# Semaphore waits in the attention loop on TensorE and in the expert write-back on VectorE are reduced

A Trainium2 kernel in raw Bass, reviewed for correctness before it was run.

## The reference

~~~python
import jax, jax.numpy as jnp
from jax import lax
import numpy as np
D_MODEL = 1024
BATCH = 1
SEQ = 128
DEPTH = 1
DEC_BATCH = 1
DEC_SEQ = 1024
PAST_LEN = 256
GRID_W = 64
A_HEADS = 4
A_HEAD_DIM = 64
A_WIDTH = A_HEADS * A_HEAD_DIM
CHUNK = 128
POOL_WINDOWS = (2, 4, 8, 16)
POOL_GROUP = 64
B_WIDTH = len(POOL_WINDOWS) * POOL_GROUP
C_HEADS = 8
QK_NOPE = 64
QK_ROPE = 32
V_DIM = 64
Q_LORA = 384
KV_LORA = 256
C_WIDTH = C_HEADS * V_DIM
MIX_WIDTH = A_WIDTH + B_WIDTH + C_WIDTH
ROPE_AXIS = QK_ROPE // 2
ROPE_THETA = 10000.0
Q_BLOCK = 128
ATTN_SCALE = (QK_NOPE + QK_ROPE) ** -0.5
OFF_U = 0
OFF_V = OFF_U + A_WIDTH
OFF_P = OFF_V + A_WIDTH
OFF_CQ = OFF_P + B_WIDTH
OFF_CKV = OFF_CQ + Q_LORA
OFF_KR = OFF_CKV + KV_LORA
PROJ_COLS = OFF_KR + QK_ROPE
N_EXPERTS = 16
EXPERT_FF = 1024
EC_CAPACITY = 2
NORM_EPS = 1e-6
kernel_name = "hybrid_diffusion_ec_mla_step"
def rmsnorm(x, g):
    xf = x.astype(jnp.float32)
    y = xf * lax.rsqrt(jnp.mean(xf * xf, axis=-1, keepdims=True) + NORM_EPS)
    return y.astype(x.dtype) * g
def axial_rope_tables(n, dtype):
    rows = n // GRID_W
    row = jnp.repeat(jnp.arange(rows), GRID_W).astype(jnp.float32)
    col = jnp.broadcast_to(jnp.arange(GRID_W), (rows, GRID_W)).reshape(-1).astype(jnp.float32)
    inv = 1.0 / (ROPE_THETA ** (jnp.arange(0, ROPE_AXIS, 2, dtype=jnp.float32) / ROPE_AXIS))
    ang_r = row[:, None] * inv[None, :]
    ang_c = col[:, None] * inv[None, :]
    return (jnp.cos(ang_r).astype(dtype), jnp.sin(ang_r).astype(dtype),
            jnp.cos(ang_c).astype(dtype), jnp.sin(ang_c).astype(dtype))
def rotate(x, cos, sin):
    h = ROPE_AXIS // 2
    x1, x2 = x[..., :h], x[..., h:]
    return jnp.concatenate([x1 * cos - x2 * sin, x1 * sin + x2 * cos], axis=-1)
def axial_rope(x, tabs):
    cos_r, sin_r, cos_c, sin_c = tabs
    return jnp.concatenate([rotate(x[..., :ROPE_AXIS], cos_r, sin_r),
                            rotate(x[..., ROPE_AXIS:], cos_c, sin_c)], axis=-1)
def chunk_mlp(u, v, w_s, b_s):
    b, n, _ = u.shape
    nc = n // CHUNK
    vc = v.reshape(b, nc, CHUNK, A_HEADS, A_HEAD_DIM)
    s = jnp.einsum('hpq,bcqhd->bcphd', w_s, vc) + b_s.T[:, :, None]
    return u * s.reshape(b, n, A_WIDTH)
def multiscale_pool(p, w_pool, pool_scale):
    b, n, _ = p.shape
    pf = p.astype(jnp.float32)
    cs = jnp.concatenate([jnp.zeros((b, 1, B_WIDTH), jnp.float32), jnp.cumsum(pf, axis=1)], axis=1)
    t = jnp.arange(n)
    outs = []
    for g, w in enumerate(POOL_WINDOWS):
        sl = slice(g * POOL_GROUP, (g + 1) * POOL_GROUP)
        left = w // 2
        right = w - 1 - left
        lo = jnp.clip(t - left, 0, n)
        hi = jnp.clip(t + right + 1, 0, n)
        seg = cs[..., sl]
        mean = (seg[:, hi] - seg[:, lo]) / (hi - lo).astype(jnp.float32)[None, :, None]
        diff = (mean - pf[..., sl]).astype(p.dtype)
        outs.append(jnp.einsum('bnc,cd->bnd', diff, w_pool[g]))
    return jnp.concatenate(outs, axis=-1) * pool_scale
def attention(q, k, v):
    b, nq, h, dq = q.shape
    nb = nq // Q_BLOCK
    qb = q.reshape(b, nb, Q_BLOCK, h, dq).transpose(1, 0, 2, 3, 4)
    def block(qi):
        s = jnp.einsum('bqhd,bkhd->bhqk', qi, k).astype(jnp.float32) * ATTN_SCALE
        pr = jax.nn.softmax(s, axis=-1).astype(v.dtype)
        return jnp.einsum('bhqk,bkhd->bqhd', pr, v)
    o = lax.map(block, qb)
    return o.transpose(1, 0, 2, 3, 4).reshape(b, nq, h * v.shape[-1])
def mla_keys_values(ckv, krope, w_kvb_l):
    b, m, _ = ckv.shape
    kv = jnp.einsum('bmr,rf->bmf', ckv, w_kvb_l).reshape(b, m, C_HEADS, QK_NOPE + V_DIM)
    k_nope, v = kv[..., :QK_NOPE], kv[..., QK_NOPE:]
    k = jnp.concatenate([k_nope, jnp.broadcast_to(krope[:, :, None, :], (b, m, C_HEADS, QK_ROPE))], axis=-1)
    return k, v
def ec_ffn(h, w_router, w1, w3, w2):
    b, n, d = h.shape
    cap = EC_CAPACITY * n // N_EXPERTS
    logits = jnp.einsum('bnd,de->bne', h, w_router).astype(jnp.float32)
    aff = jax.nn.softmax(logits, axis=-1).transpose(0, 2, 1)
    gate, idx = lax.top_k(aff, cap)
    xs = jax.vmap(lambda hb, ib: hb[ib])(h, idx)
    hid = jax.nn.silu(jnp.einsum('becd,edf->becf', xs, w1)) * jnp.einsum('becd,edf->becf', xs, w3)
    y = jnp.einsum('becf,efd->becd', hid, w2) * gate[..., None].astype(h.dtype)
    return jax.vmap(lambda ib, yb: jnp.zeros((n, d), yb.dtype).at[ib.reshape(-1)].add(yb.reshape(-1, d)))(idx, y)
def mixing(h, P, l, ctx):
    b, n, _ = h.shape
    proj = jnp.einsum('bnd,df->bnf', h, P['w_in'][l])
    u = jax.nn.gelu(proj[..., OFF_U:OFF_V])
    va = jax.nn.gelu(proj[..., OFF_V:OFF_P])
    pin = proj[..., OFF_P:OFF_CQ]
    c_q = proj[..., OFF_CQ:OFF_CKV]
    c_kv = proj[..., OFF_CKV:OFF_KR]
    k_rope = proj[..., OFF_KR:PROJ_COLS]
    out_a = chunk_mlp(u, va, P['w_s'][l], P['b_s'][l])
    out_b = multiscale_pool(pin, P['w_pool'][l], P['pool_scale'][l])
    q = jnp.einsum('bnr,rf->bnf', rmsnorm(c_q, P['q_norm_g'][l]), P['w_qb'][l])
    q = q.reshape(b, n, C_HEADS, QK_NOPE + QK_ROPE)
    ckv = rmsnorm(c_kv, P['kv_norm_g'][l])
    if ctx is None:
        all_ckv, all_krope = ckv, k_rope
    else:
        ctx_ckv, ctx_krope = ctx
        tabs = axial_rope_tables(n, h.dtype)
        q_tabs = tuple(t[:, None, :] for t in tabs)
        q = jnp.concatenate([q[..., :QK_NOPE], axial_rope(q[..., QK_NOPE:], q_tabs)], axis=-1)
        all_ckv = jnp.concatenate([ctx_ckv, ckv], axis=1)
        all_krope = jnp.concatenate([ctx_krope, axial_rope(k_rope, tabs)], axis=1)
    k, v = mla_keys_values(all_ckv, all_krope, P['w_kvb'][l])
    out_c = attention(q, k, v)
    mixed = jnp.concatenate([out_a, out_b, out_c], axis=-1)
    return jnp.einsum('bnm,md->bnd', mixed, P['w_out'][l]), ckv, k_rope
def trunk_layer(x, cond, P, l, ctx=None):
    mod = jnp.einsum('bd,df->bf', jax.nn.silu(cond), P['w_ada'][l]) + P['b_ada'][l]
    sh1, sc1, g1, sh2, sc2, g2 = jnp.split(mod[:, None, :], 6, axis=-1)
    h = rmsnorm(x, P['norm1_g'][l]) * (1 + sc1) + sh1
    mix, ckv, krope = mixing(h, P, l, ctx)
    x = x + g1 * mix
    h = rmsnorm(x, P['norm2_g'][l]) * (1 + sc2) + sh2
    x = x + g2 * ec_ffn(h, P['w_router'][l], P['w_e1'][l], P['w_e3'][l], P['w_e2'][l])
    return x, ckv, krope
def setup_inputs(seed: int = 0) -> dict:
    key = jax.random.key(seed)
    ks = jax.random.split(key, 26)
    f32 = jnp.float32
    def nrm(k, shape, scale):
        return jax.random.normal(k, shape, f32) * scale
    return {
        "x_prompt": nrm(ks[0], (BATCH, SEQ, D_MODEL), 1.0),
        "x_sample": nrm(ks[1], (DEC_BATCH, DEC_SEQ, D_MODEL), 1.0),
        "cache_ckv": nrm(ks[2], (DEC_BATCH, DEPTH, PAST_LEN, KV_LORA), 1.0),
        "cache_krope": nrm(ks[3], (DEC_BATCH, DEPTH, PAST_LEN, QK_ROPE), 1.0),
        "c": nrm(ks[4], (DEC_BATCH, D_MODEL), 1.0),
        "c_ctx": nrm(ks[5], (D_MODEL,), 1.0),
        "w_ada": nrm(ks[6], (DEPTH, D_MODEL, 6 * D_MODEL), 0.5 * D_MODEL ** -0.5),
        "b_ada": nrm(ks[7], (DEPTH, 6 * D_MODEL), 0.01),
        "norm1_g": 1.0 + nrm(ks[8], (DEPTH, D_MODEL), 0.05),
        "norm2_g": 1.0 + nrm(ks[9], (DEPTH, D_MODEL), 0.05),
        "w_in": nrm(ks[10], (DEPTH, D_MODEL, PROJ_COLS), D_MODEL ** -0.5),
        "w_s": nrm(ks[11], (DEPTH, A_HEADS, CHUNK, CHUNK), CHUNK ** -0.5),
        "b_s": 1.0 + nrm(ks[12], (DEPTH, A_HEADS, CHUNK), 0.1),
        "w_pool": nrm(ks[13], (DEPTH, len(POOL_WINDOWS), POOL_GROUP, POOL_GROUP), POOL_GROUP ** -0.5),
        "pool_scale": 1.0 + nrm(ks[14], (DEPTH, B_WIDTH), 0.1),
        "q_norm_g": 1.0 + nrm(ks[15], (DEPTH, Q_LORA), 0.05),
        "w_qb": nrm(ks[16], (DEPTH, Q_LORA, C_HEADS * (QK_NOPE + QK_ROPE)), Q_LORA ** -0.5),
        "kv_norm_g": 1.0 + nrm(ks[17], (DEPTH, KV_LORA), 0.05),
        "w_kvb": nrm(ks[18], (DEPTH, KV_LORA, C_HEADS * (QK_NOPE + V_DIM)), KV_LORA ** -0.5),
        "w_out": nrm(ks[19], (DEPTH, MIX_WIDTH, D_MODEL), MIX_WIDTH ** -0.5),
        "w_router": nrm(ks[20], (DEPTH, D_MODEL, N_EXPERTS), D_MODEL ** -0.5),
        "w_e1": nrm(ks[21], (DEPTH, N_EXPERTS, D_MODEL, EXPERT_FF), D_MODEL ** -0.5),
        "w_e3": nrm(ks[22], (DEPTH, N_EXPERTS, D_MODEL, EXPERT_FF), D_MODEL ** -0.5),
        "w_e2": nrm(ks[23], (DEPTH, N_EXPERTS, EXPERT_FF, D_MODEL), EXPERT_FF ** -0.5),
        "final_norm_g": 1.0 + nrm(ks[24], (D_MODEL,), 0.05),
    }
def reference(x_prompt, x_sample, cache_ckv, cache_krope, c, c_ctx, w_ada, b_ada, norm1_g, norm2_g,
              w_in, w_s, b_s, w_pool, pool_scale, q_norm_g, w_qb, kv_norm_g, w_kvb, w_out,
              w_router, w_e1, w_e3, w_e2, final_norm_g):
    P = {'w_ada': w_ada, 'b_ada': b_ada, 'norm1_g': norm1_g, 'norm2_g': norm2_g, 'w_in': w_in,
         'w_s': w_s, 'b_s': b_s, 'w_pool': w_pool, 'pool_scale': pool_scale, 'q_norm_g': q_norm_g,
         'w_qb': w_qb, 'kv_norm_g': kv_norm_g, 'w_kvb': w_kvb, 'w_out': w_out, 'w_router': w_router,
         'w_e1': w_e1, 'w_e3': w_e3, 'w_e2': w_e2}
    cond_ctx = c_ctx[None, :]
    xp = x_prompt
    ckvs = []
    kropes = []
    for l in range(DEPTH):
        xp, ckv_l, krope_l = trunk_layer(xp, cond_ctx, P, l)
        ckvs.append(ckv_l)
        kropes.append(krope_l)
    y_prompt = rmsnorm(xp, final_norm_g)
    new_ckv = jnp.stack(ckvs, axis=1)
    new_krope = jnp.stack(kropes, axis=1)
    xs = x_sample
    for l in range(DEPTH):
        xs, _, _ = trunk_layer(xs, c, P, l, ctx=(cache_ckv[:, l], cache_krope[:, l]))
    y_sample = rmsnorm(xs, final_norm_g)
    return (y_prompt, y_sample, new_ckv, new_krope)
_drawn_inputs = setup_inputs
def setup_inputs(seed=0):
    import zlib
    import numpy as np
    out = dict(_drawn_inputs(seed))
    spreads = {}
    factors = {'cache_ckv': 8.0,
     'cache_krope': 8.0,
     'b_ada': 4.416,
     'norm2_g': 5.258,
     'b_s': 4.629,
     'pool_scale': 4.017,
     'q_norm_g': 8.0}
    for name, (base, spread) in spreads.items():
        noise = np.random.default_rng([zlib.crc32(name.encode()), seed]).standard_normal(out[name].shape)
        drawn = base * np.exp(spread * noise) if base else spread * noise
        out[name] = __import__('jax').numpy.asarray(drawn.astype(out[name].dtype))
    for name, factor in factors.items():
        out[name] = (out[name] * factor).astype(out[name].dtype)
    return out
~~~

## The kernel before

This version passed the check below.

Parts that the change does not touch are left out, as marked.

~~~python
from contextlib import ExitStack
import numpy as np
import concourse.bass as bass
from concourse import mybir
ALU = mybir.AluOpType
ACT = mybir.ActivationFunctionType
F32 = mybir.dt.float32
U32 = mybir.dt.uint32
AX_X = mybir.AxisListType.X
P = 128
D = 1024
KD = D // P
NS, NPR = 1024, 128
T = NS + NPR
NT = T // P
GROUPS = [(0, 512), (512, 512), (1024, 128)]
GTILES = [range(0, 4), range(4, 8), range(8, 9)]
PAST = 256
KEYS = NS + PAST
ALLK = KEYS + NPR
HEADS, NOPE, ROPE, VD = 8, 64, 32, 64
QK = NOPE + ROPE
QL, KVL = 384, 256
SCALE = float(QK) ** -0.5
OFF_V, OFF_P, OFF_CQ, OFF_CKV, OFF_KR, COLS = 256, 512, 768, 1152, 1408, 1440
NE, FF = 16, 1024
CAPS, CAPP = 2 * NS // NE, 2 * NPR // NE
CAP = CAPS + CAPP
EPS = 1e-6
PAD = 8
FLAT = NS + NPR + 4 * PAD
FLAT_AT = [PAD, PAD + 512, NS + 3 * PAD]
RING = 6
# ... lines 34 to 79 left out
def build(nc, x_prompt, x_sample, cache_ckv, cache_krope, c, c_ctx, w_ada, b_ada, norm1_g, norm2_g,
# ... lines 81 to 83 left out
    JOBS = plan_jobs()
    NUM = {j[:-1]: n for n, j in enumerate(JOBS)}
    OUT = [sum(j[-1] == JOBS[n][-1] for j in JOBS[:n + 1]) for n in range(len(JOBS))]
    ctx = ExitStack()
    with ctx:
        def sb(name, shape, dt=F32):
            return ctx.enter_context(nc.sbuf_tensor(name, shape, dt))
        def sem(name):
            return ctx.enter_context(nc.semaphore(name))
        ps = ctx.enter_context(nc.psum_tensor("ps", [P, 8, 512], F32))
# ... lines 94 to 187 left out
        x2_dram = nc.dram_tensor("x2_rows", [T, D], F32, kind="Internal").ap()
        xn_dram = nc.dram_tensor("xn_rows", [T, D], F32, kind="Internal").ap()
# ... lines 190 to 209 left out
        proj_mm, q_out, k_out, v_out = sem("proj_mm"), sem("q_out"), sem("k_out"), sem("v_out")
        s_mm, max_ok, neg_ok, exp_ok, rec_ok, norm_ok = (sem(s) for s in (
            "s_mm", "max_ok", "neg_ok", "exp_ok", "rec_ok", "norm_ok"))
        t_mm, t_out_a, t_out_d, pv_mm, pv_out = (sem(s) for s in ("t_mm", "t_out_a", "t_out_d", "pv_mm", "pv_out"))
        xa_in = [sem(f"xa_in{s}") for s in range(2)]
        x2_st = [sem(f"x2_st{s}") for s in range(2)]
# ... lines 216 to 365 left out
        def _(pe):
# ... lines 367 to 372 left out
            for n, job in enumerate(JOBS):
# ... lines 374 to 400 left out
                elif kind == "g1":
                    cnd, hf = job[1], job[2]
                    row = 32 * hf + cnd
                    mm = pe.matmul(o, ident[:, row:row + 1].to_broadcast([P, P]), mod_rows,
                                   start=True, stop=True)
                elif kind == "h":
                    g, k = job[1], job[2]
                    if k == 0:
                        pe.wait_ge(xn_ok, GTILES[g][-1] + 1)
                    for a, t in enumerate(GTILES[g]):
                        mm = pe.transpose(o[:, a * P:(a + 1) * P], x_sb[:, t, k * P:(k + 1) * P], ident)
                elif kind == "va":
                    t = job[1]
                    if t == 0:
                        pe.wait_ge(w_in_in, 16)
                        evicted(pe, NUM[("h", 2, KD - 1)])
                        evicted(pe, NUM[("h", 2, KD - 2)])
                    for k in range(KD):
                        mm = pe.matmul(o[:, 0:256], hT[:, k, t * P:(t + 1) * P], w_in_sb[:, k, OFF_V:OFF_P],
                                       start=(k == 0), stop=(k == KD - 1))
                elif kind == "u":
                    mm = project(n, 0, job[1], job[2])
                elif kind == "pin":
                    mm = project(n, OFF_P, job[1], job[2])
                elif kind == "ckv":
                    mm = project(n, OFF_CKV, job[1], job[2])
                elif kind == "cq":
                    mm = project(n, OFF_CQ, job[1], job[2])
                elif kind in ("sskv", "ssq"):
                    g = job[1]
                    gn = GROUPS[g][1]
                    parts = 2 if kind == "sskv" else 3
                    base = (2 * g if kind == "sskv" else 6 + 3 * g)
                    for m in range(parts):
                        pe.wait_ge(sq_ok, base + m + 1)
                        mm = pe.matmul(o[:, 0:gn], ones, sq[:, (base + m) % 2, 0:gn],
                                       start=(m == 0), stop=(m == parts - 1))
                        if m < parts - 1:
                            mm.then_inc(raw_used, 1)
                elif kind == "kr":
                    g0, gn = GROUPS[job[1]]
                    pe.wait_ge(wrot_ok, 1)
                    for k in range(KD):
                        for q in range(4):
                            w_k = w_rot[:, k, :] if q < 2 else w_in_sb[:, k, OFF_KR:COLS]
                            mm = pe.matmul(o[32 * q:32 * q + 32, 0:gn], w_k, hT[:, k, g0:g0 + gn],
                                           start=(k == 0), stop=(k == KD - 1))
                elif kind == "gate":
                    m, g = job[1], job[2]
                    if (m, g) == (0, 0):
                        evicted(pe, NUM[("w_s",)])
                        evicted(pe, NUM[("va", NT - 1)])
                    for a, t in enumerate(GTILES[g]):
                        for j in range(2):
                            h = 2 * m + j
                            mm = pe.matmul(o[64 * j:64 * j + 64, a * P:(a + 1) * P], va[:, t, h * 64:(h + 1) * 64],
                                           wsT[:, h, :], start=True, stop=True)
                elif kind == "pool":
                    m, g = job[1], job[2]
                    pe.wait_ge(wpool_in, 16 * 4)
                    pe.wait_ge(diff_ok, 2)
                    gn, at = GROUPS[g][1], FLAT_AT[g]
                    mm = pe.matmul(o[:, 0:gn], w_pool_sb[:, m, :], win_sum[2 * m][:, at:at + gn],
                                   start=True, stop=True)
                elif kind == "cache_c":
                    pe.wait_ge(cache_in, 16 * 6)
                    for k in range(2):
                        for s in range(2):
                            mm = pe.transpose(o[:, (2 * k + s) * P:(2 * k + s + 1) * P],
                                              cache_c[:, s, k * P:(k + 1) * P], ident)
                elif kind == "cache_r":
                    for s in range(2):
                        mm = pe.transpose(o[:, s * P:(s + 1) * P], cache_r[:, s, :], ident)
                elif kind == "new":
                    evicted(pe, NUM[("sskv", 2)])
                    for k in range(2):
                        pe.transpose(o[:, k * P:(k + 1) * P], ckvT[:, k, KEYS:ALLK], ident)
                    evicted(pe, NUM[("kr", 2)])
                    mm = pe.transpose(o[:, KVL:KVL + NOPE], kT[64:128, 0, KEYS:ALLK], ident[64:128, 64:128])
                if kind != "ada":
                    mm.then_inc(job_mm, 1)
            last = len(JOBS) - 1
            for n in range(last - 7, last + 1):
                evicted(pe, n)
            with pe.Fori(0, 4) as i:
                pe.wait_ge(wq_ok, i + 1)
                pe.wait_ge(exp_ok, i * 18)
                for j in range(2):
                    for g, (g0, gn) in enumerate(GROUPS):
                        for k in range(3):
                            mm = pe.matmul(bank[3 * j + g][:, 0:gn], wq[:, k, j, :], cqT[:, k, g0:g0 + gn],
                                           start=(k == 0), stop=(k == 2))
                        mm.then_inc(proj_mm, 1)
                pe.wait_ge(wkv_in, i * 64 + 64)
                for g, (k0, kn) in enumerate(((0, 512), (512, 512), (1024, 384))):
                    pe.wait_ge(q_out, i * 6 + g + 1)
                    for k in range(2):
                        mm = pe.matmul(bank[g][:, 0:kn], wkv[:, k, 0, :], ckvT[:, k, k0:k0 + kn],
                                       start=(k == 0), stop=(k == 1))
                    mm.then_inc(proj_mm, 1)
                for g, tiles in enumerate((range(0, 4), range(4, 8), range(8, 11))):
                    pe.wait_ge(q_out, i * 6 + 3 + g + 1)
                    for a, kt in enumerate(tiles):
                        for k in range(2):
                            mm = pe.matmul(bank[3 + g][:, a * P:(a + 1) * P], ckvT[:, k, kt * P:(kt + 1) * P], wkv[:, k, 1, :],
                                           start=(k == 0), stop=(k == 1))
                    mm.then_inc(proj_mm, 1)
                def score(n, ch):
                    t, j = divmod(n, 2)
                    slot = 3 * (n % 2)
                    q = qT[:, j, t * P:(t + 1) * P]
                    if ch == 0:
                        if n == 0:
                            pe.wait_ge(k_out, i * 3 + 3)
                            pe.wait_ge(q_out, i * 6 + 6)
                        if n == 1:
                            pe.wait_ge(v_out, i * 3 + 3)
                        if n >= 2:
                            pe.wait_ge(exp_ok, i * 18 + n - 1)
                    if t < NT - 1:
                        k0, kn = ((0, 512), (512, 512), (1024, 256))[ch]
                    else:
                        k0, kn = KEYS, NPR
                    mm = pe.matmul(bank[slot + ch][:, 0:kn], q, kT[:, j, k0:k0 + kn], start=True, stop=True)
                    if ch == 2 or t == NT - 1:
                        mm.then_inc(s_mm, 1)
                def turn(n, ch):
                    t = n // 2
                    if ch == 0:
                        pe.wait_ge(norm_ok, i * 18 + n + 1)
                        if n <= 16:
                            pe.wait_ge(t_out_d, i * 16 + n) if n > 0 else pe.wait_ge(t_out_a, i * 34)
                        else:
                            pe.wait_ge(t_out_a, i * 34 + 33)
                    else:
                        pe.wait_ge(t_out_a, i * 34 + 2 * n + ch)
                    tiles = (4, 4, 2)[ch] if t < NT - 1 else 1
                    for a in range(tiles):
                        kt = 4 * ch + a
                        mm = pe.transpose(bank[6][:, a * P:(a + 1) * P], prob[n % 2][:, kt * P:(kt + 1) * P], ident)
                    mm.then_inc(t_mm, 1)
                def weigh(t):
                    if t < NT - 1:
                        pe.wait_ge(t_out_a, i * 34 + 4 * t + 4)
                        pe.wait_ge(t_out_d, i * 16 + 2 * t + 2)
                        tiles = range(10)
                    else:
                        pe.wait_ge(t_out_a, i * 34 + 34)
                        tiles = range(10, 11)
                    pe.wait_ge(pv_out, i * NT + t)
                    for kt in tiles:
                        for j in range(2):
                            src = kt if t < NT - 1 else 0
                            mm = pe.matmul(bank[7][64 * j:64 * j + 64, 0:P], v_sb[:, kt, 64 * j:64 * j + 64],
                                           probT[:, 2 * (t % 2) + j, src * P:(src + 1) * P],
                                           start=(kt == tiles[0]), stop=(kt == tiles[-1]))
                    mm.then_inc(pv_mm, 1)
                units = 2 * NT
                for n in range(units + 3):
                    chunks = 3 if n < 16 else 1
                    turned = 0 <= n - 2 < units
                    if n < units:
                        score(n, 0)
                    if turned:
                        turn(n - 2, 0)
                    if n % 2 == 0 and n >= 4:
                        weigh((n - 4) // 2)
                    for ch in (1, 2):
                        if n < units and ch < chunks:
                            score(n, ch)
                        if turned and n - 2 < 16:
                            turn(n - 2, ch)
            pe.wait_ge(w_out_in, 16)
            pe.wait_ge(exp_ok, 72)
            pe.wait_ge(pv_out, 4 * NT)
            evicted(pe, NUM[("pool", 1, 2)])
            def h2_turn(t):
                pe.wait_ge(x2n_ok, t + 1)
                for hf in range(2):
                    if t >= 1:
                        pe.wait_ge(h2_out_d if hf else h2_out_a, t)
                    for a in range(4):
                        kk = 4 * hf + a
                        mm = pe.transpose(bank[4 + hf][:, a * P:(a + 1) * P], x2n[t % 2][:, kk * P:(kk + 1) * P], ident)
                    mm.then_inc(h2_mm, 1)
            def logits(g):
                g0, gn = GROUPS[g]
                pe.wait_ge(h2_out_a, GTILES[g][-1] + 1)
                pe.wait_ge(h2_out_d, GTILES[g][-1] + 1)
                if g:
                    pe.wait_ge(lg_out, g)
                else:
                    pe.wait_ge(w_r_in, 16)
                    pe.wait_ge(t_out_a, 4 * 34)
                for k in range(KD):
                    mm = pe.matmul(bank[6][0:NE, 0:gn], w_r[:, k, :], h2T[:, k, g0:g0 + gn],
                                   start=(k == 0), stop=(k == KD - 1))
                mm.then_inc(lg_mm, 1)
            for t in range(NT):
                for hf in range(2):
                    x = 2 * t + hf
                    if x >= 4:
                        pe.wait_ge(o_out, x - 3)
                    for k in range(KD):
                        mm = pe.matmul(bank[x % 4], mixT[:, k, t * P:(t + 1) * P],
                                       w_out_sb[:, k, hf * 512:(hf + 1) * 512], start=(k == 0), stop=(k == KD - 1))
                    mm.then_inc(o_mm, 1)
                if t >= 1:
                    h2_turn(t - 1)
                if t in (5,):
                    logits(0)
            h2_turn(NT - 1)
            logits(1)
            logits(2)
            pe.wait_ge(lg_out, 3)
            for t in range(NT):
                mm = pe.transpose(bank[7][:, t * NE:(t + 1) * NE], aff[0:NE, t * P:(t + 1) * P], ident[0:NE, 0:NE])
            mm.then_inc(r_mm, 1)
            pe.wait_ge(r_step, R_PROB)
            for t in range(NT):
                mm = pe.transpose(bank[t // 4][0:NE, (t % 4) * P:(t % 4 + 1) * P], prob_e[:, t, :], ident)
            mm.then_inc(r_mm, 1)
            pe.wait_ge(r_step, R_TOP)
            pe.transpose(bank[4][:, 0:NE], top_val[0:NE, 0:CAPS], ident[0:NE, 0:NE])
            pe.transpose(bank[4][:, NE:2 * NE], top_idx_f[0:NE, 0:CAPS], ident[0:NE, 0:NE])
            pe.transpose(bank[4][0:CAPP, 2 * NE:3 * NE], top_val[0:NE, CAPS:CAP], ident[0:NE, 0:NE])
            pe.transpose(bank[4][0:CAPP, 3 * NE:4 * NE], top_idx_f[0:NE, CAPS:CAP],
                         ident[0:NE, 0:NE]).then_inc(r_mm, 1)
            def gathered(half, b, k, q, first=False):
                if k == 0:
                    pe.wait_ge(rows_in[b], half * 16 + 16)
                    pe.wait_ge(rows_p_in[b], half * 16 + 16)
                if not (first and k < 2):
                    pe.wait_ge(tr_out, q - 1)
                o = bank[6 + k % 2]
                pe.transpose(o[:, 0:CAPS], x_rows[b][:, k * P:(k + 1) * P], ident)
                pe.transpose(o[:, CAPS:CAP], x_rows_p[b][0:CAPP, k * P:(k + 1) * P],
                             ident[0:CAPP, 0:CAPP]).then_inc(tr_mm, 1)
            def back(e, k, q):
                if k == 0:
                    pe.wait_ge(y_out, e * 8 + 8)
# ... lines 642 to 644 left out
                pe.transpose(o[0:CAPP, P:2 * P], yT[:, k, CAPS:CAP], ident).then_inc(tr_mm, 1)
            def expert(half, b, first=False, final=False):
                e = half * 2 + b
                for f in range(8):
# ... lines 649 to 652 left out
                    if f == 0:
                        pe.wait_ge(tr_out, e * 16 + (8 if first else 0))
                    for w, o, freed in ((w1, bank[f % 2], silu_ok), (w3, bank[2 + f % 2], hid_ok)):
                        if not (first and f < 2):
                            pe.wait_ge(freed, e * 8 + f - 1)
                        for k in range(KD):
                            mm = pe.matmul(o[:, 0:CAP], w[s][:, k, (f % 4) * P:(f % 4 + 1) * P], xsT[b][:, k, :],
                                           start=(k == 0), stop=(k == KD - 1))
                        mm.then_inc(h_mm, 1)
                    if not first:
                        back(e - 1, f, e * 16 + f)
                for dm in range(8):
                    if dm == 0:
                        pe.wait_ge(w2_in[0], e * 16 + 16)
                        pe.wait_ge(w2_in[1], e * 16 + 16)
                        pe.wait_ge(hid_ok, e * 8 + 8)
                    if not (first and dm < 2):
                        pe.wait_ge(y_out, e * 8 + dm - 1)
                    for f in range(8):
                        mm = pe.matmul(bank[4 + dm % 2][:, 0:CAP], w2[f // 4][:, f % 4, dm * P:(dm + 1) * P],
                                       hidT[:, f, :], start=(f == 0), stop=(f == 7))
                    mm.then_inc(y_mm, 1)
                    if not final:
                        gathered(half + b, 1 - b, dm, e * 16 + 8 + dm)
            pe.wait_ge(r_step, R_PICK)
            for k in range(KD):
                gathered(0, 0, k, k, first=True)
            expert(0, 0, first=True)
            with pe.Fori(0, NE // 2 - 1) as i2:
                expert(i2, 1)
                expert(i2 + 1, 0)
            expert(NE // 2 - 1, 1, final=True)
            for k in range(KD):
                back(NE - 1, k, NE * 16 - 8 + k)
        @block.scalar
        def _(act):
# ... lines 689 to 743 left out
            with act.Fori(0, 4) as i:
# ... lines 745 to 748 left out
                def turned(n, ch):
# ... lines 750 to 752 left out
                    act.activation(probT[:, 2 * (t % 2) + j, ch * 512:ch * 512 + w], bank[6][:, 0:w],
                                   ACT.Copy).then_inc(t_out_a, 1)
                units = 2 * NT
                for n in range(units + 1):
                    if n >= 1:
                        turned(n - 1, 0)
                    if n < units:
# ... lines 760 to 765 left out
                        act.activation(prob[n % 2][:, 0:w], src, ACT.Exp, bias=a_neg[:, n % 4:n % 4 + 1], scale=SCALE,
                                       accum_out=a_sum[:, n % 4:n % 4 + 1]).then_inc(exp_ok, 1)
                    if 1 <= n <= 16:
                        turned(n - 1, 1)
# ... lines 770 to 789 left out
            act.activation(prob_e, logit, ACT.Exp).then_inc(r_exp, 1)
            def expert(e, first=False):
                for f in range(8):
                    act.wait_ge(h_mm, e * 16 + 2 * f + 1)
                    if not (first and f < 2):
                        act.wait_ge(hid_ok, e * 8 + f - 1)
                    act.activation(silu_h[:, f % 2, :], bank[f % 2][:, 0:CAP], ACT.Silu).then_inc(silu_ok, 1)
                for dm in range(8):
# ... lines 798 to 801 left out
                    ins.then_inc(y_out, 1)
            expert(0, first=True)
            with act.Fori(1, NE) as e:
                expert(e)
            for t in range(NT):
                s = t % 4
# ... lines 808 to 812 left out
        def _(dve):
# ... lines 814 to 940 left out
            with dve.Fori(0, 4) as i:
# ... lines 942 to 961 left out
                def weighed(t):
                    dve.wait_ge(pv_mm, i * NT + t + 1)
                    dve.tensor_copy(mreg[:, bass.ds(i * T + 4 * T + t * P, P)], bank[7][:, 0:P]).then_inc(pv_out, 1)
                for n in range(units):
                    w = KEYS if n < 16 else NPR
# ... lines 967 to 973 left out
                    if n % 2 and n >= 3:
                        weighed((n - 3) // 2)
                    dve.wait_ge(exp_ok, i * 18 + n + 1)
                    dve.reciprocal(a_rec[:, r:r + 1], a_sum[:, r:r + 1]).then_inc(rec_ok, 1)
                    dve.wait_ge(rec_ok, i * 18 + n + 1)
                    dve.tensor_scalar(prob[n % 2][:, 0:w], prob[n % 2][:, 0:w], a_rec[:, r:r + 1], None,
                                      ALU.mult).then_inc(norm_ok, 1)
                    if 1 <= n <= 16:
                        t, j = divmod(n - 1, 2)
                        dve.wait_ge(t_mm, i * 50 + 3 * n)
                        dve.tensor_copy(probT[:, 2 * (t % 2) + j, 1024:KEYS], bank[6][:, 0:256]).then_inc(t_out_d, 1)
                weighed(NT - 1)
            def h2_evict(t):
# ... lines 987 to 990 left out
                    ins = dve.tensor_scalar(h2T[:, kk, t * P:(t + 1) * P], bank[5][:, a * P:(a + 1) * P],
                                            gain2[:, cnd, kk:kk + 1], modT[:, cnd, 24 + kk:25 + kk], ALU.mult, ALU.add)
                ins.then_inc(h2_out_d, 1)
            def logits_out(g):
                g0, gn = GROUPS[g]
                dve.wait_ge(lg_mm, g + 1)
                dve.tensor_copy(aff[0:NE, g0:g0 + gn], bank[6][0:NE, 0:gn]).then_inc(lg_out, 1)
            dve.wait_ge(gain_ok, 2)
            for t in range(NT):
                s, cnd = t % 2, t // 8
                if t >= 2:
                    dve.wait_ge(x2_st[s], 16 * (t // 2))
                    dve.wait_ge(ss2_ok, t - 1)
                for hf in range(2):
                    x = 2 * t + hf
                    dve.wait_ge(o_mm, x + 1)
                    dve.tensor_tensor(x2[s][:, hf * 512:(hf + 1) * 512], bank[x % 4],
                                      g1_rows[:, cnd, hf * 512:(hf + 1) * 512], ALU.mult).then_inc(o_out, 1)
                dve.wait_ge(o_out, 2 * t + 2)
                dve.wait_ge(xa_in[s], 16 * (t // 2 + 1))
                dve.tensor_tensor(x2[s], x2[s], x_again[s], ALU.add).then_inc(x2_ok, 1)
                dve.wait_ge(ss2_ok, t + 1)
                dve.tensor_scalar(ss2[:, s:s + 1], ss2[:, s:s + 1], 1.0 / D, EPS, ALU.mult, ALU.add).then_inc(var2_ok, 1)
                dve.wait_ge(sqrt2_ok, t + 1)
                dve.reciprocal(rs2[:, s:s + 1], rs2[:, s:s + 1]).then_inc(rec2_ok, 1)
                dve.wait_ge(rec2_ok, t + 1)
                dve.tensor_scalar(x2n[s], x2[s], rs2[:, s:s + 1], None, ALU.mult).then_inc(x2n_ok, 1)
                if t >= 1:
                    h2_evict(t - 1)
                if t == 5:
                    logits_out(0)
            h2_evict(NT - 1)
            logits_out(1)
            logits_out(2)
            done = [0]
            def routed(ins):
                done[0] += 1
                ins.then_inc(r_step, 1)
                dve.wait_ge(r_step, done[0])
            dve.wait_ge(r_mm, 1)
            routed(dve.tensor_copy(logit.rearrange("p t e -> p (t e)"), bank[7][:, 0:NT * NE]))
            routed(dve.tensor_reduce(r_stat[:, 0, :], logit, AX_X, ALU.max))
            routed(dve.tensor_tensor(logit, logit, r_stat[:, 0, :].unsqueeze(2).to_broadcast([P, NT, NE]), ALU.subtract))
            assert done[0] == R_SHIFT
            dve.wait_ge(r_exp, 1)
            routed(dve.tensor_reduce(r_stat[:, 1, :], prob_e, AX_X, ALU.add))
            routed(dve.reciprocal(r_stat[:, 2, :], r_stat[:, 1, :]))
            routed(dve.tensor_tensor(prob_e, prob_e, r_stat[:, 2, :].unsqueeze(2).to_broadcast([P, NT, NE]), ALU.mult))
            assert done[0] == R_PROB
            dve.wait_ge(r_mm, 2)
            routed(dve.tensor_copy(aff[0:NE, :], ps[0:NE, 0:3, :].rearrange("p b f -> p (b f)")[:, 0:T]))
            for cnd, (a, z, at, cap) in enumerate(((0, NS, 0, CAPS), (NS, T, CAPS, CAPP))):
                for r in range(cap // 8):
                    v = top_val[0:NE, at + 8 * r:at + 8 * r + 8]
                    routed(dve.max(v, aff[0:NE, a:z]))
                    dve.max_index(top_idx[:, at + 8 * r:at + 8 * r + 8], v, aff[0:NE, a:z])
                    routed(dve.match_replace(aff[0:NE, a:z], v, aff[0:NE, a:z], -1.0))
            routed(dve.tensor_copy(top_idx_f[0:NE, :], top_idx[:]))
            routed(dve.tensor_scalar(top_idx_f[0:NE, CAPS:CAP], top_idx_f[0:NE, CAPS:CAP], float(NS), None, ALU.add))
            assert done[0] == R_TOP
            dve.wait_ge(r_mm, 3)
            dve.tensor_copy(picked[:, 0, :], bank[4][:, 0:NE])
            dve.tensor_copy(picked[0:CAPP, 2, :], bank[4][0:CAPP, 2 * NE:3 * NE])
            dve.tensor_copy(pick_s[:], bank[4][:, NE:2 * NE])
            routed(dve.tensor_copy(pick_p[0:CAPP, :], bank[4][0:CAPP, 3 * NE:4 * NE]))
            assert done[0] == R_PICK
            def gathered(b, k, q):
                dve.wait_ge(tr_mm, q + 1)
                for cnd, (a, z) in enumerate(((0, CAPS), (CAPS, CAP))):
                    ins = dve.tensor_scalar(xsT[b][:, k, a:z], bank[6 + k % 2][:, a:z], gain2[:, cnd, k:k + 1],
                                            modT[:, cnd, 24 + k:25 + k], ALU.mult, ALU.add)
                ins.then_inc(tr_out, 1)
            def back(e, b, k, q, first=False):
                if k == 0 and not first:
                    dve.wait_ge(added, (e - 1) * 16)
                    dve.wait_ge(added_p, (e - 1) * 16)
                dve.wait_ge(tr_mm, q + 1)
                o = bank[6 + k % 2]
                dve.tensor_scalar(y_rows[b][:, k * P:(k + 1) * P], o[:, 0:P],
                                  creg[:, bass.ds(T + 612 + e, 1)], None, ALU.mult)
                dve.tensor_scalar(y_rows_p[b][0:CAPP, k * P:(k + 1) * P], o[0:CAPP, P:2 * P],
                                  creg[0:CAPP, bass.ds(T + 612 + 2 * NE + e, 1)], None, ALU.mult).then_inc(tr_out, 1)
            def expert(e, b, first=False, second=False, final=False):
                for f in range(8):
                    dve.wait_ge(silu_ok, e * 8 + f + 1)
                    dve.wait_ge(h_mm, e * 16 + 2 * f + 2)
                    dve.tensor_tensor(hidT[:, f, :], bank[2 + f % 2][:, 0:CAP], silu_h[:, f % 2, :],
                                      ALU.mult).then_inc(hid_ok, 1)
                    if not first:
                        back(e - 1, 1 - b, f, e * 16 + f, first=second)
                for dm in range(8):
                    if not final:
                        gathered(1 - b, dm, e * 16 + 8 + dm)
            for k in range(KD):
                gathered(0, k, k)
            expert(0, 0, first=True)
            expert(1, 1, second=True)
            expert(2, 0)
            with dve.Fori(1, NE // 2 - 1) as i2:
                expert(i2 * 2 + 1, 1)
                expert(i2 * 2 + 2, 0)
            expert(NE - 1, 1, final=True)
            for k in range(KD):
                back(NE - 1, 1, k, NE * 16 - 8 + k)
            for t in range(NT):
                s = t % 4
                dve.wait_ge(fss_ok, t + 1)
                dve.tensor_scalar(rs_x[:, t:t + 1], ss_x[:, t:t + 1], 1.0 / D, EPS, ALU.mult, ALU.add).then_inc(fvar_ok, 1)
                dve.wait_ge(fsqrt_ok, t + 1)
                dve.reciprocal(rx[:, t:t + 1], rs_x[:, t:t + 1]).then_inc(frec_ok, 1)
                dve.wait_ge(frec_ok, t + 1)
                if t == 0:
                    dve.wait_ge(frow_in, 16)
                dve.scalar_tensor_tensor(out=x_fin[s], in0=x_fin[s], scalar=rx[:, t:t + 1], in1=final_row,
                                         op0=ALU.mult, op1=ALU.mult).then_inc(fin_ok, 1)
        @block.gpsimd
        def _(pool):
            steps = [0]
            def then(ins):
                steps[0] += 1
                ins.then_inc(pool_step, 1)
                pool.wait_ge(pool_step, steps[0])
            pool.wait_ge(ada_mm, 24)
            pool.memset(pin, 0.0).then_inc(pool_cleared, 1)
            pool.wait_ge(inv_in, 16)
            for m in range(2):
                evicted(pool, NUM[("pin", m, 2)])
                p, a, b = pin[:, m, :], win_sum[2 * m], win_sum[2 * m + 1]
                then(pool.memset(b[:, 0:FLAT], 0.0))
                then(pool.memset(a[:, 0:FLAT], 0.0))
                then(pool.tensor_tensor(a[:, 1:FLAT], p[:, 1:FLAT], p[:, 0:FLAT - 1], ALU.add))
                lo = 64 if m == 0 else 0
                then(pool.tensor_tensor(b[lo:, 2:FLAT - 1], a[lo:, 1:FLAT - 2], a[lo:, 3:FLAT], ALU.add))
                if m == 1:
                    then(pool.tensor_tensor(a[:, 4:FLAT - 4], b[:, 2:FLAT - 6], b[:, 6:FLAT - 2], ALU.add))
                    then(pool.tensor_tensor(b[64:, 8:FLAT - 8], a[64:, 4:FLAT - 12], a[64:, 12:FLAT - 4], ALU.add))
                then(pool.tensor_tensor(a[0:64, :], a[0:64, :], inv_sb[0:64, m, :], ALU.mult))
                then(pool.tensor_tensor(a[64:, :], b[64:, :], inv_sb[64:, m, :], ALU.mult))
                pool.tensor_tensor(a, a, p, ALU.subtract).then_inc(diff_ok, 1)
            computed(pool, NUM[("kr", 2)])
            pool.memset(cache_r, 0.0).then_inc(crope_zero, 1)
            def gather(e, b, later=True):
                if later:
                    pool.wait_ge(h_mm, (e - 2) * 16 + 1)
                pool.tensor_copy(idx_g[b][:], pick_s[:, e:e + 1])
                pool.tensor_copy(idx_gp[b][0:CAPP, :], pick_p[0:CAPP, e:e + 1]).then_inc(idx_ok, 1)
                pool.wait_ge(idx_ok, e + 1)
                pool.indirect_dma_start(out=x_rows[b], out_offset=None, in_=xn_dram,
                                        in_offset=bass.IndirectOffsetOnAxis(ap=idx_g[b][:], axis=0)
                                        ).then_inc(rows_in[b], 16)
                pool.indirect_dma_start(out=x_rows_p[b][0:CAPP, :], out_offset=None, in_=xn_dram,
                                        in_offset=bass.IndirectOffsetOnAxis(ap=idx_gp[b][0:CAPP, :], axis=0)
                                        ).then_inc(rows_p_in[b], 16)
            def scatter(e, b, ready):
                pool.tensor_copy(idx_s[:], pick_s[:, e:e + 1])
                pool.tensor_copy(idx_sp[0:CAPP, :], pick_p[0:CAPP, e:e + 1]).then_inc(sidx_ok, 1)
                pool.wait_ge(sidx_ok, e + 1)
                pool.wait_ge(tr_out, ready)
                pool.indirect_dma_start(out=x2_dram, out_offset=bass.IndirectOffsetOnAxis(ap=idx_s[:], axis=0),
                                        in_=y_rows[b], in_offset=None, compute_op=ALU.add).then_inc(added, 16)
                pool.indirect_dma_start(out=x2_dram,
                                        out_offset=bass.IndirectOffsetOnAxis(ap=idx_sp[0:CAPP, :], axis=0),
                                        in_=y_rows_p[b][0:CAPP, :], in_offset=None,
                                        compute_op=ALU.add).then_inc(added_p, 16)
                pool.wait_ge(added, (e + 1) * 16)
                pool.wait_ge(added_p, (e + 1) * 16)
            pool.wait_ge(r_step, R_PICK)
            for s in range(2):
                pool.wait_ge(xn_st[s], 16 * (5 - s))
                pool.wait_ge(x2_st[s], 16 * (5 - s))
            gather(0, 0, later=False)
            gather(1, 1, later=False)
            for e in range(NE):
                if e + 2 < NE:
                    gather(e + 2, e % 2)
                scatter(e, e % 2, min(e * 16 + 24, NE * 16))
R_SHIFT, R_PROB = 3, 6
R_TOP = R_PROB + 1 + 2 * (CAP // 8) + 2
R_PICK = R_TOP + 1
LAST_SQ = {2 * g + 1: ("sskv", g) for g in range(3)} | {6 + 3 * g + 2: ("ssq", g) for g in range(3)}
_INS = ['x_prompt', 'x_sample', 'cache_ckv', 'cache_krope', 'c', 'c_ctx', 'w_ada', 'b_ada', 'norm1_g', 'norm2_g',
        'w_in', 'w_s', 'b_s', 'w_pool', 'pool_scale', 'q_norm_g', 'w_qb', 'kv_norm_g', 'w_kvb', 'w_out', 'w_router',
        'w_e1', 'w_e3', 'w_e2', 'final_norm_g']
_OUTS = [(1, NPR, D), (1, NS, D), (1, 1, NPR, KVL), (1, 1, NPR, ROPE)]
def kernel(**inputs):
    import concourse.bacc as _bacc
    from concourse.bass_utils import run_bass_kernel_spmd as _run
    nc = _bacc.Bacc("TRN2", target_bir_lowering=False, num_devices=1)
    arrays, args = {}, []
    for name, a in [(n, inputs[n]) for n in _INS] + list(tables().items()):
        a = np.ascontiguousarray(a)
        arrays[f"in_{name}_dram"] = a
        args.append(nc.dram_tensor(f"in_{name}_dram", a.shape, mybir.dt.from_np(a.dtype), kind="ExternalInput").ap())
    for i, shape in enumerate(_OUTS):
        args.append(nc.dram_tensor(f"out_{i}_dram", shape, F32, kind="ExternalOutput").ap())
# ... lines 1186 to 1189 left out
~~~

## The change

The change removes semaphore waits that other waits already imply. In the head-pair loop, TensorE no longer re-waits at the start of each trip for the previous trip's exponentials, its last transposed block and its last weighted-value copy, because waits on `norm_ok` and `t_out_a` already stand behind those events. On VectorE the write-back of expert 1 skips two waits for zero scatters, and the flag is renamed `unscattered` to cover both experts whose row buffer is still fresh.

~~~diff
--- before.py
+++ after.py
@@ -483,9 +483,8 @@
             for n in range(last - 7, last + 1):
                 evicted(pe, n)
             with pe.Fori(0, 4) as i:
                 pe.wait_ge(wq_ok, i + 1)
-                pe.wait_ge(exp_ok, i * 18)
                 for j in range(2):
                     for g, (g0, gn) in enumerate(GROUPS):
                         for k in range(3):
                             mm = pe.matmul(bank[3 * j + g][:, 0:gn], wq[:, k, j, :], cqT[:, k, g0:g0 + gn],
@@ -527,12 +526,12 @@
                 def turn(n, ch):
                     t = n // 2
                     if ch == 0:
                         pe.wait_ge(norm_ok, i * 18 + n + 1)
-                        if n <= 16:
-                            pe.wait_ge(t_out_d, i * 16 + n) if n > 0 else pe.wait_ge(t_out_a, i * 34)
-                        else:
+                        if n == 17:
                             pe.wait_ge(t_out_a, i * 34 + 33)
+                        elif n > 0:
+                            pe.wait_ge(t_out_d, i * 16 + n)
                     else:
                         pe.wait_ge(t_out_a, i * 34 + 2 * n + ch)
                     tiles = (4, 4, 2)[ch] if t < NT - 1 else 1
                     for a in range(tiles):
@@ -546,9 +545,10 @@
                         tiles = range(10)
                     else:
                         pe.wait_ge(t_out_a, i * 34 + 34)
                         tiles = range(10, 11)
-                    pe.wait_ge(pv_out, i * NT + t)
+                    if t > 0:
+                        pe.wait_ge(pv_out, i * NT + t)
                     for kt in tiles:
                         for j in range(2):
                             src = kt if t < NT - 1 else 0
                             mm = pe.matmul(bank[7][64 * j:64 * j + 64, 0:P], v_sb[:, kt, 64 * j:64 * j + 64],
@@ -1069,24 +1069,24 @@
                 dve.tensor_scalar(y_rows[b][:, k * P:(k + 1) * P], o[:, 0:P],
                                   creg[:, bass.ds(T + 612 + e, 1)], None, ALU.mult)
                 dve.tensor_scalar(y_rows_p[b][0:CAPP, k * P:(k + 1) * P], o[0:CAPP, P:2 * P],
                                   creg[0:CAPP, bass.ds(T + 612 + 2 * NE + e, 1)], None, ALU.mult).then_inc(tr_out, 1)
-            def expert(e, b, first=False, second=False, final=False):
+            def expert(e, b, first=False, unscattered=False, final=False):
                 for f in range(8):
                     dve.wait_ge(silu_ok, e * 8 + f + 1)
                     dve.wait_ge(h_mm, e * 16 + 2 * f + 2)
                     dve.tensor_tensor(hidT[:, f, :], bank[2 + f % 2][:, 0:CAP], silu_h[:, f % 2, :],
                                       ALU.mult).then_inc(hid_ok, 1)
                     if not first:
-                        back(e - 1, 1 - b, f, e * 16 + f, first=second)
+                        back(e - 1, 1 - b, f, e * 16 + f, first=unscattered)
                 for dm in range(8):
                     if not final:
                         gathered(1 - b, dm, e * 16 + 8 + dm)
             for k in range(KD):
                 gathered(0, k, k)
             expert(0, 0, first=True)
-            expert(1, 1, second=True)
-            expert(2, 0)
+            expert(1, 1, unscattered=True)
+            expert(2, 0, unscattered=True)
             with dve.Fori(1, NE // 2 - 1) as i2:
                 expert(i2 * 2 + 1, 1)
                 expert(i2 * 2 + 2, 0)
             expert(NE - 1, 1, final=True)
~~~

## The check

The check is the build for the chip, then a run in the instruction-level simulator with its race detector on. The run must end, and the outputs must be finite and agree with the reference within bounds. The ways it can end:

A. it passes
B. a data race: two accesses to the same memory (SBUF, PSUM or DRAM) that nothing orders, a PSUM bank conflict among them
C. a semaphore race: a wait that different increments can meet, or an increment or clear that is not ordered with a wait and can change what the wait sees
D. deadlock or hang: instructions wait on each other for ever, whether the build finds the cycle, the simulator stops, or the run times out
E. NaN or inf turns up in an output or on the way
F. wrong values: finite, but they differ from the reference by more than the check allows
G. a read of memory that was never written or still holds another tile's data, or an access out of bounds
H. the build refuses the kernel: no space, an operand or instruction that the hardware rules do not allow, or a check of the builder such as low-precision accumulation
I. the chip stops the program with an error

## The review, before the run

Five waits disappear. Each needs another line that orders the same pair of accesses. At `i = 0` the three TensorE waits were on 0 and did nothing, so only trips 1 to 3 matter.

**Banks 0–5, `pe.wait_ge(exp_ok, i * 18)` removed.** The q projections write `bank[3 * j + g]`. The last readers in the previous trip are the row maxima (VectorE) and exponentials (ScalarE) of units 14 to 17.
- At its step n=19 TensorE ran `turn(17, 0)`, which waits `norm_ok` for `(i-1)*18 + 18 = i*18`.
- VectorE raises that count only after `dve.wait_ge(exp_ok, i * 18 + n + 1)` with n=17, which is the removed value. Its reads for the maxima come earlier in its own stream, because the exponential needs `a_neg`.
- A second path exists. `weigh(8)` waits `t_out_a` for `(i-1)*34 + 34`, and ScalarE issues `turned(17, 0)` after the exponential of unit 17.

**Bank 6, `t_out_a >= i * 34` removed from `turn(0, 0)`.** ScalarE's counts per trip are 2 for each of units 0 to 15 and 1 each for units 16 and 17, so 34. `weigh(8)` is the last work of the previous trip and waits for exactly that total. VectorE's last read of bank 6 is unit 15's third chunk, covered by `t_out_d` `(i-1)*16 + 16` at `turn(16, 0)`. For n=1 to 16 and n=17 the rewritten branches give the old waits.

**Bank 7, `pv_out >= i * NT` removed from `weigh(0)`.** This place deserves the least trust. TensorE waited only for `(i-1)*9 + 8` in the previous trip, so no `pv_out` wait covers the ninth copy, `weighed(NT - 1)`.
- That copy is inside VectorE's loop, after the units. It precedes every VectorE instruction of the next trip.
- `weigh(0)` is issued at n=4, after `turn(0, 0)`, `turn(1, 0)` and `turn(2, 0)`, which wait `norm_ok` for `i*18 + 1`, `+2` and `+3`.
- VectorE reaches those increments only after the ninth copy. The Trainium skill's page "PSUM — Partial Sum Buffer" describes VectorE's queue as strict FIFO.
- The step from a later increment back to an earlier instruction is already relied on in the version that passed. `gathered` and `back` increment `tr_out` only on their second instruction. The first three copies out of `bank[4]` carry no increment, yet TensorE rewrites that bank behind `R_PICK`.
- The transitive step is not new either. `turn(17, 0)` reads probabilities first written by ScalarE with only `norm_ok` behind it.

For t=1 to 8 the `pv_out` wait is kept.

**`probT`.** `weigh(8)` reads slots 0 and 1, and the next trip's unit 0 refills slot 0. ScalarE writes it after `t_mm` of `turn(0, 0)`, which TensorE issues after `weigh(8)`. This is safe and unchanged.

**`qT`, `kT`, `v_sb`.** Their evictions follow `proj_mm`, issued after all score and weigh matmuls of the previous trip. This is safe.

**`y_rows`, `unscattered=True` on `expert(2, 0)`.** It calls `back(1, 1, …)`, whose old waits were `added >= (1 - 1) * 16 = 0` and the same for `added_p`, so nothing is lost. Expert 1 is the first to write `y_rows[1]`. The first real reuse is `back(2, 0, …)` from `expert(3, 1)` in the loop, which still waits for 16, the completion of scatter 0. No visible call still uses the old keyword.

**Semaphores and liveness.** No increment is added, moved or removed. Every kept target is unchanged, and removing waits cannot create a cycle. After the loop TensorE still waits `exp_ok` 72 and `pv_out` 36, equal to 4·18 and 4·9.

**Build and numerics.** Shapes, operands, dtypes and arithmetic order are unchanged.

The residual risk is a detector that refuses the bank 7 chain, or left-out code that depends on a removed wait. All removed facts remain implied, so neither looks likely.

Chances: A 93%, B 4%, C 1%, D 0.5%, E 0.2%, F 0.6%, G 0.3%, H 0.3%, I 0.1%.

Forecast: A

## The result

The version passed the check.

## Which parts matter

Each of these was run through the same check:

- the change without its part at lines 487 to 487 (from `pe.wait_ge(exp_ok, i * 18)`) of the kernel before: passed the check
- the change without its part at lines 531 to 535 (from `if n <= 16:`) of the kernel before: passed the check
- the change without its part at lines 550 to 550 (from `pe.wait_ge(pv_out, i * NT + t)`) of the kernel before: passed the check

## Why

Each removed TensorE wait named an event that another kept wait still reaches. At `i = 0` the three TensorE waits asked for 0, so only trips 1 to 3 of the head-pair loop matter.

**Banks 0–5.** The next q projections overwrite banks that ScalarE's exponentials read. The last of these is unit 17, which reads bank 3.
- `turn(17, 0)` of the previous trip waits `pe.wait_ge(norm_ok, i * 18 + n + 1)`, that is 18 per trip. VectorE raises that count only behind `dve.wait_ge(exp_ok, i * 18 + n + 1)`, which for n = 17 is the removed value.
- `weigh(8)`, the last TensorE work of the trip, waits `t_out_a` for 34 per trip, and ScalarE's 34th increment follows that exponential.
- A slip that would break it: hoisting the next projections above `turn(17, 0)`. Unless the left-out code behind `wq_ok` orders the two, bank 3 could then be overwritten while unit 17 still reads it (not run).

**Bank 6.** ScalarE reads 2·16 + 2 = 34 blocks per trip and `weigh(8)` waits for all 34. VectorE reads 16, and `turn(16, 0)` waits for the sixteenth. So `turn(0, 0)` needs no further wait for bank 6.
- The rewritten branch had to keep n = 17 apart. Under `elif n > 0`, TensorE at `turn(17, 0)` would wait for `t_out_d` at `i*16 + 17`.
- VectorE raises that only in the next trip. Before that it stands at `weighed(NT - 1)`, waiting for the `pv_mm` of `weigh(8)`, which TensorE issues after `turn(17, 0)`. Both would wait for ever (not run).

**Bank 7.** This was the least obvious removal. In the previous trip TensorE waited `pv_out` only up to eight copies, so no `pv_out` wait covers the ninth.
- `weighed(NT - 1)` stands inside VectorE's loop, after the units. It precedes every `norm_ok` increment of the next trip in the same in-order stream.
- `weigh(0)` comes at n = 4, after `turn(2, 0)` has waited for `i*18 + 3`.
- A slip that would break it: deferring the ninth copy on VectorE to n = 3 of the next trip. The visible waits up to `weigh(0)` reach VectorE's work of n = 2 and no further, so `weigh(0)` could overwrite bank 7 before the copy (not run).

**`y_rows`.** `expert(2, 0)` calls `back(1, 1, …)`, whose removed waits were for `(1 - 1) * 16 = 0`. Expert 1 is the first to write `y_rows[1]`, so nothing was being protected. In the dynamic loop the waits stay.
- The wait that really needs care is the tail `back(NE - 1, 1, …)`, which waits `added` for 14·16 = 224, covering scatter 13 out of `y_rows[1]`. No gather follows expert 15's to imply that order, so passing `first=True` there would leave the overwrite unordered (not run).

**Liveness.** No increment was added, moved or removed, and kept targets are the same. After the loop TensorE still waits for 72 = 4·18 exponentials and 36 = 4·9 copies.

**What the runs say.** The whole change passed. It also passed with any one of the three TensorE parts put back, so none of these three exists to compensate for another. No run put back the `unscattered` part alone. The runs do not show which ordering path the race detector used, nor whether the change saves time.

## On a chip

No chip run is shown. The bank 7 order rests on VectorE finishing an earlier copy before a later instruction's increment. The Trainium skill's page "PSUM — Partial Sum Buffer" supports this with a strict FIFO queue and increments that fire on completion, and it warns that a collision there ends in an error status and wrong data. That completions follow the queue order is inferred from this, so a chip run would still be needed to test it.

## The review in hindsight

The forecast was right. The deciding step was bank 7. The review saw that "no `pv_out` wait covers the ninth copy" and did not stop there. It placed `weighed(NT - 1)` in VectorE's stream and `weigh(0)` at n = 4 in TensorE's, and found the `norm_ok` waits of `turn(0, 0)` to `turn(2, 0)` between them.

It then checked that the kernel that had passed already relied on a later increment covering an earlier instruction of the same engine (`tr_out` on the second of two instructions, the copies out of `bank[4]` behind `R_PICK`). That lowered the doubt about the detector, which the review still named as a residual risk.

The counts of 34, 16, 18 and 9 per trip are correct. It also worked out that the two scatter waits dropped for expert 2 were waits for 0.

## What to carry to other kernels

When a wait is removed, write down the event it named and find another wait on the same engine whose increment can only come after that event, with numbers for the trip boundary as well as the middle of a trip. A different semaphore may carry the order when the removed event precedes the increment in the producing engine's in-order stream; check that both are engine instructions that complete in that order, because DMAs on one queue need not complete in issue order and an increment on a trailing nop, with no covering wait or drain before it, is no completion signal. A wait for 0 protects nothing. When a branch over unit numbers is rewritten, check that every kept target can still be reached within its trip.
